# A change to a kernel

A Trainium2 kernel in Tile. Each change is traced through the code before it is run; then its result is given, and at the end why.

## The inputs

From the reference program:

~~~python
D_MODEL = 1024
BATCH = 1
SEQ = 512
DEPTH = 2
GRID_W = 64
CTX_LEN = 256
MLA_HEADS = 8
MLA_NOPE = 64
MLA_ROPE = 32
MLA_V = 64
MLA_QK = MLA_NOPE + MLA_ROPE
MLA_WIDTH = MLA_HEADS * MLA_V
Q_RANK = 256
KV_RANK = 128
SC_WIDTH = 256
SC_K = 3
CF_WIDTH = 256
CF_K = 31
D_MIX = MLA_WIDTH + SC_WIDTH + CF_WIDTH
IN_SPLITS = (Q_RANK, KV_RANK, MLA_ROPE, MLA_WIDTH, SC_WIDTH, SC_WIDTH, SC_WIDTH, SC_WIDTH, 2 * CF_WIDTH, CF_WIDTH)
D_IN = Q_RANK + KV_RANK + MLA_ROPE + MLA_WIDTH + 4 * SC_WIDTH + 3 * CF_WIDTH
ROPE_THETA = 10000.0
Q_BLOCK = 128
EPS = 1e-6
LN_EPS = 1e-5
DEPTH_2 = 1
HEAD_DIM = 64
N_HEADS_DIL = 8
N_HEADS_FOX = 8
D_DIL = N_HEADS_DIL * HEAD_DIM
D_FOX = N_HEADS_FOX * HEAD_DIM
D_MIX_2 = D_DIL + D_FOX
D_IN_2 = 3 * D_DIL + 3 * D_FOX + N_HEADS_FOX
DILATED_BRANCHES = ((128, 1), (512, 4), (2048, 16))
SEG = 128
BLOCK_Q = 128
N_BUCKETS = 32
MAX_DISTANCE = 2048
N_GROUPS = 4
EXPERTS_PER_GROUP = 8
N_EXPERTS = N_GROUPS * EXPERTS_PER_GROUP
D_EXPERT = 256
def setup_inputs(seed=0):
    out = dict(first_inputs(seed))
    for name, value in second_inputs(seed + 1).items():
        if name != "x":
            out[name + "_2"] = value
    return out
def setup_inputs(seed=0):
    import zlib
    import numpy as np
    out = dict(_drawn_inputs(seed))
    spreads = {}
    factors = {'q_norm_w': 8.0,
     'kv_norm_w': 5.466,
     'q_head_norm_w': 8.0,
     'k_head_norm_w': 8.0,
     'cf_conv_b': 3.1,
     'cf_ln_w': 4.962,
     'cf_ln_b': 4.354,
     'cf_pw_b': 3.43,
     'out_norm_dil_2': 4.054,
     'out_norm_fox_2': 3.52,
     'ffn_norm_2': 3.076,
     'b_router_group_2': 8.0,
     'b_router_expert_2': 8.0,
     'final_norm_2': 2.739}
    for name, (base, spread) in spreads.items():
        noise = np.random.default_rng([zlib.crc32(name.encode()), seed]).standard_normal(out[name].shape)
        drawn = base * np.exp(spread * noise) if base else spread * noise
        out[name] = __import__('jax').numpy.asarray(drawn.astype(out[name].dtype))
    for name, factor in factors.items():
        out[name] = (out[name] * factor).astype(out[name].dtype)
    return out
~~~

## The kernel

This version passes the check below. Parts that the changes do not touch are left out, as marked.

~~~python
import math
from contextlib import ExitStack
import numpy as np
import concourse.bass as bass
import concourse.tile as tile
from concourse import mybir
from concourse.masks import make_identity
F32 = mybir.dt.float32
F32R = mybir.dt.float32r
I32 = mybir.dt.int32
U32 = mybir.dt.uint32
AF = mybir.ActivationFunctionType
OP = mybir.AluOpType
AX = mybir.AxisListType
D = 1024
T = 512
TC = 256
N_IN = 2720
N_IN2 = 3080
H = 8
NE = 32
DE = 256
EPS = 1e-6
LN_EPS = 1e-5
SM1 = 96 ** -0.5
UNIT = 1040
EV1 = (1, 0)
EV2 = (1, 0)
EVV = (1, 0)
PTC = 3
PS2 = (3, 2, 2)
FV = (0, 0, 0, 1)
FT = ((0, 2, 1), (2, 3, 3), (3, 4, 3))
HB = 2
def host_constants():
    f = np.float32
    rows = T // 64
    pr = np.repeat(np.arange(rows, dtype=f), 64)
    pc = np.tile(np.arange(64, dtype=f), rows)
    inv = (f(10000.0) ** (-np.arange(8, dtype=f) / f(8))).astype(f)
    ang = np.concatenate([pr[:, None] * inv, pc[:, None] * inv], axis=-1).astype(f)
    cos, sin = np.cos(ang).astype(f), np.sin(ang).astype(f)
    rope = np.stack([np.concatenate([cos, cos], -1), np.concatenate([sin, sin], -1)], 1)
    d = np.arange(1024) - 512
    dist = np.maximum(d, 0)
    d32 = np.maximum(dist, 1).astype(f)
    large = 16 + (np.log(d32 / f(16)) / f(math.log(2048 / 16)) * f(16)).astype(np.int32)
    bucket = np.where(dist < 16, dist, np.minimum(large, 31))
    n = (d <= 128).astype(int) + (d % 4 == 0) + (d % 16 == 0)
    ok = (d >= 0) & (n > 0)
    onehot = np.zeros((33, 1024), f)
    onehot[bucket, np.arange(1024)] = 1.0
    onehot[32] = np.where(ok, np.log(np.maximum(n, 1)), -1e30)
    onehot = onehot[:, ::-1].copy()
    return {"k_rope": rope.reshape(T, 64).astype(f), "k_bucket": onehot}
class Fill:
    def __init__(self, gens):
        self.gens, self.ready, self.debt = list(gens), [], 0.0
    def run(self, cost):
        self.debt += cost
        while self.debt > 0 and (self.gens or self.ready):
            while len(self.ready) < 3 and self.gens:
                g = self.gens.pop(0)
                next(g)
                self.ready.append(g)
            c = next(self.ready[0], None)
            if c is None:
                self.ready.pop(0)
            else:
                self.debt -= c
    def level(self):
        self.debt = min(self.debt, 2.0)
TA, TB, PB, LNS = 3, 2, 4, 0.75
FP = (0.9, 0.9)
FF = (0.3, 0.2, 0.3)
PTB = 3
# ... lines 77 to 88 stand in the diff
HACT = (2, 3)
OORD = (4, 5, 0, 1, 6, 7, 2, 3)
class K:
    def __init__(self, tc, I, out, dbg=None):
        self.tc, self.nc, self.I, self.out, self.dbg = tc, tc.nc, I, out, dbg or {}
        self.es = ExitStack()
        self.nlo = 0
        self.single = False
    def pool(self, name, side=None, space=None, reuse="tile"):
        kw = {}
        if side:
            kw["side"] = side
        if space is not None:
            kw["space"] = space
        if space is not bass.MemoryType.DRAM:
            kw["reuse_waits"] = reuse
        return self.tc.alloc_tile_pool(name=name, bufs=1, **kw)
    def setup(self):
        nc = self.nc
        self.cp = self.pool("const")
        self.wp = self.pool("wpool")
        self.ps = self.pool("psum", space=bass.MemoryType.PSUM)
        self.dr = self.pool("dram", space=bass.MemoryType.DRAM)
        self.sp = self.pool("small")
        cp = self.cp
        self.ident = cp.tile([128, 128], F32, name="ident")
        make_identity(nc, self.ident)
        self.identr = cp.tile([128, 128], F32R, name="identr")
        nc.vector.tensor_copy(self.identr, self.ident)
        self.ones = cp.tile([128, 128], F32, name="ones")
        nc.vector.memset(self.ones, 1.0 / 256)
    def pa(self, name="pa"):
        return self.ps.tile([128, 1024], F32, name=name, tag="A", bufs=2)
    def second_banks(self):
        self.ps.release()
        self.ps = self.pool("psum2", space=bass.MemoryType.PSUM)
        self.single = True
    def pb(self, name="pb"):
        return self.ps.tile([128, 512], F32, name=name, tag="A", bufs=PS2[0]) if self.single else self.pa(name)[:, :512]
    def ph(self, name="ph"):
        if self.single:
            return self.pb(name), self.pb(name)
        p = self.pa(name)
        return p[:, :512], p[:, 512:]
    def pt(self, name="ptr"):
        return self.ps.tile([128, 512], F32, name=name, tag="T", bufs=PS2[1] if self.single else 2)
    def pc(self, name="pc"):
        return self.ps.tile([128, 512], F32, name=name, tag="C", bufs=PS2[2] if self.single else 1)
    def po(self, name="po"):
        return self.ps.tile([128, 512], F32, name=name, tag="O", bufs=1)
    def p1(self, name="p1"):
        self.np1 = getattr(self, "np1", 0) + 1
        return self.po(name) if self.np1 % 2 else self.pc(name)
    def lo_engine(self, w=None):
        nc = self.nc
        self.nlo += 1
        return nc.vector
    def split(self, hi, lo, src, eng=None):
        nc = self.nc
        nc.scalar.activation(hi, src, AF.Copy)
        return (eng or nc.vector).tensor_tensor(lo, src, hi.bitcast(F32), op=OP.subtract)
    def evac(self, out, src, pat):
        self.nev = getattr(self, "nev", 0) + 1
        if pat[self.nev % len(pat)]:
            self.nc.scalar.activation(out, src, AF.Copy)
        else:
            self.nc.vector.tensor_copy(out, src)
    def wraw(self, src, ring=None):
        raw = (ring or self.wp).tile([128, UNIT], F32, name="wraw", tag="raw", bufs=8 if ring else 4)
        r3 = raw[:, :1024].rearrange("p (a b) -> p a b", a=2)
        self.nc.sync.dma_start(r3, src)
        return r3
    def wunit(self, src, shape, q=None, eng=None, pool=None, tag=None, ring=None, later=None):
        nc, wp = self.nc, ring or self.wp
        n = int(np.prod(shape[1:]))
        P = shape[0]
        raw = wp.tile([128, UNIT], F32, name="wraw", tag="raw", bufs=8 if ring else 4)
        if pool is not None:
            hi = pool.tile([128, n], F32R, name="whi", tag=tag + "h", bufs=1)
            lo = pool.tile([128, n], F32R, name="wlo", tag=tag + "l", bufs=1)
# ... lines 169 to 189 left out
    def rsq(self, out, src, scale, eps, pool=None):
# ... lines 191 to 195 left out
        V.tensor_scalar(h, src, -0.5 * scale, -0.5 * eps, op0=OP.mult, op1=OP.add)
# ... lines 197 to 205 left out
    def vectors(self, vp, first):
        nc, I, cp = self.nc, self.I, self.cp
        rows = lambda a: a.rearrange("(j p) -> j p", p=128)
# ... lines 209 to 224 left out
        if first:
            v = load("vec0", [rows(I[n][l]) for n in ("b_mod", "norm_w") for l in range(2)])
# ... lines 227 to 230 left out
        v = [load("vec3", [rows(I[n][0]) for n in ("attn_norm_2", "out_norm_dil_2", "out_norm_fox_2", "ffn_norm_2")])]
        for l in range(2):
            v.append(load(f"vec{l + 1}", [I["cf_conv_w"][l].rearrange("k (i p) -> (k i) p", p=128),
                                          I["sc_conv_w"][l].rearrange("k (i p) -> (k i) p", p=128)] +
                          [rows(I[n][l]) for n in ("cf_conv_b", "cf_ln_w", "cf_ln_b", "cf_pw_b")] +
# ... lines 236 to 248 left out
    def cond(self):
# ... lines 250 to 254 left out
        nc.scalar.activation(th, cc, AF.Tanh, scale=0.5)
# ... lines 256 to 260 left out
    def mod_part(self, l, part, pool, bank, ring=None):
# ... lines 262 to 264 left out
        def piece(s, j):
# ... lines 266 to 277 left out
            if j == 6:
                rows = pool.tile([128, 256], F32, name="mrow", tag="mrow", bufs=2)
                nc.scalar.activation(rows, p[:, :256], AF.Copy)
                p = self.pt("pcol")[:, :256]
                for k in range(2):
                    nc.tensor.transpose(p[:, k * 128:(k + 1) * 128], rows[:, k * 128:(k + 1) * 128], self.ident)
# ... lines 284 to 293 left out
    def mod_gate(self, l, outs):
        nc = self.nc
        for s, o in enumerate(outs):
            for hf in range(2):
# ... lines 298 to 302 left out
                nc.scalar.activation(o[:, hf * 512:(hf + 1) * 512], p, AF.Copy)
# ... lines 304 to 314 left out
    def make_h(self, pool, tiles, hT, col, sc, sh):
        nc = self.nc
        for q in range(2):
# ... lines 318 to 323 left out
            for k in range(4):
                c = q * 4 + k
                if k in HACT:
                    nc.scalar.activation(hf[:, k, :], p[:, k, :], AF.Identity, scale=sc[:, c:c + 1],
# ... lines 328 to 334 left out
            nc.scalar.activation(hi, hf, AF.Copy)
            nc.vector.tensor_tensor(lo, hf, hi.bitcast(F32), op=OP.subtract)
            yield
    def turn_h(self, pair):
        nc = self.nc
        for q in range(2):
# ... lines 341 to 346 left out
            if q:
                nc.scalar.activation(o, p, AF.Copy)
            else:
                nc.vector.tensor_copy(o, p)
    def scale_h(self, pair, hT, col, sc, sh):
        nc = self.nc
        for q in range(2):
# ... lines 354 to 359 left out
            nc.scalar.activation(hi, f, AF.Copy)
# ... lines 361 to 364 left out
    def latents(self, l, hT, wl, ts):
# ... lines 366 to 369 left out
        for a, t in enumerate(ts):
# ... lines 371 to 378 left out
            nc.scalar.activation(L[:, c0:416], p[:, :n], AF.Copy)
            sq = tr.tile([128, 768], F32, name="sq", tag="sq", bufs=2)
            if doq:
                nc.scalar.activation(sq[:, :256], L[:, 0:256], AF.Square, scale=0.5 ** 0.5, accum_out=ss[:, 0, a:a + 1])
# ... lines 383 to 391 left out
    def layer(self, l, hT, wl):
# ... lines 393 to 437 left out
        def gate2(g):
            def evac(p, c, n):
                nc.scalar.activation(g[:, c:c + n], p, AF.Tanh, scale=0.5)
# ... lines 441 to 448 left out
        def cf_a(i):
# ... lines 450 to 454 left out
            def evac(p, c, n):
                nc.scalar.activation(z[:, zo[c] + 15:zo[c] + 15 + n], p, AF.Copy)
            yield from cm(1952 + i * 128, evac, self.p1)
        def cf_g(i):
            z, th = zs[i], tmp("thc")
            def evac(p, c, n):
                nc.scalar.activation(th[:, c:c + n], p, AF.Tanh, scale=0.5)
# ... lines 462 to 480 left out
        def sc_in(i):
# ... lines 482 to 486 left out
            def evac(p, c, n):
                o = 514 if c else 1
                nc.scalar.activation(u[:, o:o + n], p, AF.Copy)
# ... lines 490 to 515 left out
        def norm_conv():
# ... lines 517 to 542 left out
            for i in range(2):
                nc.vector.tensor_tensor(d[i], d[i], prs[:, :NTOK], op=OP.mult)
                th = za[i][:, :NTOK]
                nc.scalar.activation(th, d[i], AF.Tanh, scale=lnh[:, 0, i:i + 1], bias=lnh[:, 1, i:i + 1])
                nc.vector.tensor_scalar(d[i], d[i], lnw[:, i:i + 1], lnb[:, i:i + 1], op0=OP.mult, op1=OP.add)
                nc.vector.scalar_tensor_tensor(d[i], th, 1.0, d[i], op0=OP.add, op1=OP.mult)
            for i in range(2):
                yield
                y = za[i]
                for c, n in ((0, 512), (512, 256)):
# ... lines 553 to 557 left out
                    nc.scalar.activation(y[:, c:c + n], p, AF.Identity, scale=0.25, bias=pwh[:, i:i + 1])
# ... lines 559 to 561 left out
        parts = {}
        parts[0] = self.qkv_cT(0, *lat[0][:2], tr, qnw, kvnw, last)
        for t in range(len(lat), 6, 2):
            self.latents(l, hT, wl, (t, t + 1))
        for t in range(6):
            if t < 5:
                parts[t + 1] = self.qkv_cT(t + 1, *lat[t + 1][:2], tr, qnw, kvnw, last)
            self.qkv_tile(l, t, lat[t][0], lat[t][2], parts[t], tr, qtm, ktm, vtm, tabs, last)
# ... lines 570 to 652 left out
    def rowscale(self, v, n, scale, eps):
        nc, sp = self.nc, self.sp
        rs = sp.tile([128, 8], F32, name="rsf", bufs=1)
        self.rsq(rs[:, :n], v, scale, eps)
# ... lines 657 to 675 left out
    def qkv_tile(self, l, t, L, kss, cT, tr, qtm, ktm, vtm, tabs, last):
# ... lines 677 to 688 left out
        nc.scalar.activation(kt[:, :, 0:64], pkv[:, :, 0:64], AF.Copy)
        nc.scalar.activation(vs, pkv[:, :, 64:128], AF.Copy)
        nc.sync.dma_start(vtm[t].rearrange("p (h n) -> p h n", h=8), vs)
        if doq:
# ... lines 693 to 697 left out
            nc.scalar.activation(qt, pq[:, :768].rearrange("p (h n) -> p h n", h=8), AF.Copy)
# ... lines 699 to 733 left out
    def mla_prep(self, h, ap, qtm, ktm, vtm, qk, last):
# ... lines 735 to 745 left out
        def pieces():
            for nm, raw, t0, t1, jj in todo:
# ... lines 748 to 752 left out
                c = slice(t0 * 128, t1 * 128)
                pp = p[:96, :(t1 - t0) * 128]
                nc.scalar.activation(hi[:, c], pp, AF.Copy, scale=w)
# ... lines 756 to 758 left out
    def mla_scores(self, qkv, g, ap):
# ... lines 760 to 763 left out
        for t in (2 * g, 2 * g + 1):
# ... lines 765 to 769 left out
            S = pS[:, :768 - k0]
            P = ap.tile([128, 768], F32, name="P", tag="P", bufs=PB)[:, :768 - k0]
            nm = sp.tile([128, 1], F32, name="nm", bufs=4)
            nc.vector.tensor_reduce(nm, S, axis=AX.X, op=OP.max, negate=True)
            nc.vector.tensor_scalar(nm, nm, SM1, None, op0=OP.mult)
            l = sp.tile([128, 1], F32, name="ll", bufs=4)
            nc.scalar.activation(P, S, AF.Exp, bias=nm, scale=SM1, accum_out=l)
# ... lines 777 to 780 left out
    def mla_out(self, h, g, qkv, Ps, ap, oa):
# ... lines 782 to 814 left out
        nc.scalar.activation(t, pO[64:128], AF.Copy)
# ... lines 816 to 983 left out
    def values(self, half, ts, hT, vst, z=None):
# ... lines 985 to 991 left out
        parts = ((0, 256), (256, 520)) if half else ((0, 512),)
        for t in ts:
            ps = self.ph("pv2") if half else (self.pb("pv2"),)
            for i, (c0, c1) in enumerate(parts):
# ... lines 996 to 1008 left out
    def second_attention(self, hT):
# ... lines 1010 to 1034 left out
        nc.scalar.activation(e, e, AF.Exp, scale=-1.0)
# ... lines 1036 to 1045 left out
        cs = bp.tile([8, 512], F32, name="cs")
        nc.vector.tensor_scalar(cs, p[:8], -1.0, None, op0=OP.mult)
        cd = self.dr.tile([8, 512], F32, name="cd")
        nc.sync.dma_start(cd, cs)
        qk = [[None, None] for _ in range(8)]
        def proj(g, a):
# ... lines 1052 to 1061 left out
            nc.scalar.activation(hi, p, AF.Copy, scale=s)
# ... lines 1063 to 1083 left out
        def pair(g, o):
# ... lines 1085 to 1089 left out
            nc.scalar.activation(hi, o, AF.Copy, scale=w)
# ... lines 1091 to 1147 left out
    def head_scores(self, g, e, qk, cd):
# ... lines 1149 to 1161 left out
        p2, p3, p1 = (self.pb("pS2") for _ in range(3))
# ... lines 1163 to 1182 left out
    def head_out(self, g, e, Ps, vst, oh):
# ... lines 1184 to 1196 left out
        def pv(j, x):
            r = slice(0, 64) if j in (0, 3) else slice(64, 128)
# ... lines 1199 to 1211 left out
        nc.scalar.activation(o[:, 128:], pO[64:128, 128:], AF.Copy)
        nc.scalar.activation(o[:, :128], pO[0:64, :128], AF.Copy)
        nc.vector.tensor_tensor(o[:, 128:], pO[0:64, 128:], o[:, 128:], op=OP.add)
    def second_out(self):
# ... lines 1216 to 1221 left out
        self.wsl = self.ep.tile([128, 32 + NX], F32, name="wsl")
        self.scat = self.ep.tile([128, 32 + NX], U32, name="scat")
        self.tok = self.ep.tile([128, 32 + NX], U32, name="tok")
        self.exinfo = self.ep.tile([1, 1 + NX], I32, name="exinfo")
        self.order = self.ep.tile([1, NE - AH], I32, name="order")
# ... lines 1227 to 1231 left out
        def tile(t):
# ... lines 1233 to 1256 left out
            nc.scalar.activation(h3, x.rearrange("p (c k) -> p k c", k=8), AF.Copy, scale=rs)
# ... lines 1258 to 1279 left out
        R["before"] = c.tile([128, 128], F32R, name="before")
        V.tensor_scalar(R["before"], jp, 0.0, None, op0=OP.is_gt)
# ... lines 1282 to 1324 left out
        nc.tensor.matmul(pr[:, 0:32], R["before"], both[:, t], start=(t == 0), stop=True)
# ... lines 1326 to 1333 left out
    def tables_of(self, pos, c0, n, c, name):
# ... lines 1335 to 1340 left out
        i = V.tensor_tensor(self.tok[:, c0:c0 + n], pf, ez, op=OP.add)
        V.tensor_copy(self.scat[:, c0:c0 + n], pf)
        return i
    def weights_of(self, w, c0, n):
        self.nc.vector.tensor_scalar(self.wsl[:, c0:c0 + n], w, 0.5, None, op0=OP.mult)
    def route_weights(self, c):
# ... lines 1347 to 1368 left out
        ws = c.tile([128, NE - AH], F32, name="wsort")
        self.take(ws, R["wpos"][:, AH:])
        self.weights_of(ws, AH, NE - AH)
    def route_end(self):
# ... lines 1373 to 1376 left out
        self.wd = [self.ex_wd(self.ws[2][e]) for e in range(WH)]
    def sort_experts(self, c):
        nc, R = self.nc, self.R
        V = nc.vector
        n = NE - AH
        big = lambda name: c.tile([128, 1024], F32, name=name, tag="ys", bufs=4)[:, :n * n].rearrange("p (a b) -> p a b", a=n)
# ... lines 1383 to 1400 left out
        take(o, R["io"][:, AH:NE])
        V.tensor_copy(self.order, o[0:1])
        ps = c.tile([128, n], F32, name="psort")
        take(ps, R["pos"][:, AH:NE])
        self.tables_of(ps, AH, n, c, "s")
    def route_extra(self, c):
# ... lines 1407 to 1409 left out
        cap = c.tile([128, 32], F32, name="cap")
        V.memset(cap[:, :AH], 128.0)
        k = cap[:, AH:]
        V.memset(k, float(TIERS[-1][1]))
        for (lim, x), (_, y) in zip(TIERS, TIERS[1:]):
            f = c.tile([128, NE - AH], F32, name="tier", tag="tier", bufs=2)
# ... lines 1416 to 1418 left out
        V.tensor_tensor(over, R["run"], cap, op=OP.subtract)
# ... lines 1420 to 1440 left out
        V.tensor_tensor(x, oh, cap[:, None, None, :].to_broadcast([128, 4, 2, 32]), op=OP.mult)
# ... lines 1442 to 1477 left out
        for w in (g, u):
            v = w.rearrange("(p k) n -> p k n", k=8)
            for j in range(2):
                if i % 5 == 4:
                    r = self.wp.tile([128, UNIT], F32, name="wraw", tag="raw", bufs=4)[:, :1024]
                    r = r.rearrange("p (k n) -> p k n", k=4)
                else:
                    r = self.eraw("eraw", 4, 256)
                nc.sync.dma_start(r, v[:, 4 * j:4 * j + 4, :])
                gu.append(r)
                yield
    def ex_load(self, i, g, u):
        gu = []
        for _ in self.ex_loads(i, g, u, gu):
            pass
        return gu
    def ex_wd(self, d):
        wd = []
        for k in range(2):
            t = self.wp.tile([128, UNIT], F32R, name="w" + "hl"[k], tag=("whi", "wlo")[k], bufs=4).bitcast(F32)[:, :1024]
            self.nc.sync.dma_start(t, d[k * 128:(k + 1) * 128, :])
            wd.append(t)
        return wd
    def turn8(self, out, x, n=128, early=False):
        nc = self.nc
        if n <= 64:
            p = self.pt("pturn").rearrange("p (k n) -> p k n", k=8)[:, :, :n]
            ps = [p[:, 0:4], p[:, 4:8]]
        else:
            ps = [p.rearrange("p (k n) -> p k n", k=4)[:, :, :n] for p in self.ph("pturn")]
        for k in range(8):
            nc.tensor.transpose(ps[k // 4][:, k % 4, :], x[:n, k * 128:(k + 1) * 128], self.ident[:n, :n])
        nc.scalar.activation(out[:, 0:4], ps[0], AF.Copy)
        if early:
            nc.scalar.activation(out[:, 4:8], ps[1], AF.Copy)
        else:
            nc.vector.tensor_copy(out[:, 4:8], ps[1])
    def ex_x(self, tokcol, xg, mp, n=128, early=False):
        nc = self.nc
        nc.gpsimd.indirect_dma_start(out=xg[:n], out_offset=None, in_=self.h2d[:, :],
                                     in_offset=bass.IndirectOffsetOnAxis(ap=tokcol[:n], axis=0),
                                     bounds_check=511, oob_is_err=False)
        m = 128 if n > 64 else 64
        x = mp.tile([128, 8, 128], F32, name="exT", tag="exT", bufs=2)[:, :, :m]
        self.turn8(x, xg, m, early)
        return x
    def ex_gu(self, gu, x, mp):
        p = self.pc("pgu").rearrange("p (s c n) -> p s c n", s=2, c=2)
        for s in range(2):
            for c in range(2):
                for k in range(8):
                    self.last = self.nc.tensor.matmul(p[:, s, c, :], gu[2 * s + k // 4][:, k % 4, c * 128:(c + 1) * 128],
                                                      x[:, k, :], start=(k == 0), stop=(k == 7))
        return self.ex_act(p, mp)
    def ex_half(self, gu, x, mp):
        p = self.pc("pgu")
        for s in range(2):
            for k in range(8):
                r = slice(k % 2 * 64, k % 2 * 64 + 64)
                self.nc.tensor.matmul(p[r, s * 256:s * 256 + 256], x[:, k, :], gu[2 * s + k // 4][:, k % 4, :],
                                      start=(k < 2), stop=(k > 5))
        g = mp.tile([128, 512], F32, name="eg", tag="eg", bufs=2)
        self.nc.scalar.activation(g, p, AF.Copy)
        return g
    def ex_fold(self, g, mp):
        p = self.pt("pfold")[:, :256].rearrange("p (s c n) -> p s c n", s=2, c=2)
        for s in range(2):
            for c in range(2):
                j = (2 * s + c) * 128
                self.nc.tensor.matmul(p[:, s, c, :], g[:, j:j + 128], self.fold, start=True, stop=True)
        return self.ex_act(p, mp)
    def ex_act(self, p, mp):
        nc = self.nc
        h = mp.tile([128, 2, 128], F32, name="eh", tag="eh", bufs=3)[:, :, :p.shape[3]]
        nc.scalar.activation(h, p[:, 0], AF.Tanh, scale=0.5)
        nc.vector.scalar_tensor_tensor(h, h, 1.0, p[:, 0], op0=OP.add, op1=OP.mult)
        nc.vector.tensor_tensor(h, p[:, 1], h, op=OP.mult)
        return h
    def ex_down(self, wd, h, py):
        for s in range(2):
# ... lines 1558 to 1577 stand in the diff
            self.nc.scalar.activation(hi, p, AF.Copy, scale=w)
            self.nc.vector.scalar_tensor_tensor(lo, p, w, hi.bitcast(F32), op0=OP.mult, op1=OP.subtract)
    def ex_scatter(self, ys, scatcol, n=128):
        return self.nc.gpsimd.indirect_dma_start(out=self.yd[:, :],
                                                 out_offset=bass.IndirectOffsetOnAxis(ap=scatcol[:n], axis=0),
                                                 in_=ys, in_offset=None, bounds_check=1023, oob_is_err=False)
    def ex_select(self, sel, tokcol, b, n, mp):
        f = mp.tile([128, 1], F32, name="tokf", tag="tokf", bufs=2)[:n]
        self.nc.vector.tensor_copy(f, tokcol[:n])
        for t in range(4):
            self.nc.vector.tensor_scalar(sel[b:b + n, t * 128:(t + 1) * 128], self.R["io"][:n], 128.0 * t, f,
                                         op0=OP.add, op1=OP.is_equal)
    def ex_add(self, sel, parts, t):
        for p, c in zip(self.ph("psel"), (slice(0, 512), slice(512, 1024))):
            for k in range(2):
                self.nc.tensor.matmul(p, sel[:, t * 128:(t + 1) * 128], parts[k][:, c], start=(k == 0), stop=(k == 1))
            x = self.xk[:, t, c]
            self.nc.vector.tensor_tensor(x, p, x, op=OP.add)
    def finish(self, add):
        nc = self.nc
        raw = self.eraw
        fs = raw("fs")[:, :8].rearrange("p (a t) -> p a t", a=2)
        os = []
        for t in range(4):
            add(t)
            x = self.xk[:, t, :]
            o = raw("fo")
            nc.scalar.activation(o, x, AF.Square, accum_out=fs[:, 0, t:t + 1])
            if not FV[t]:
                nc.gpsimd.tensor_tensor(o, x, self.fin, op=OP.mult)
            os.append(o)
            for a, b, at in FT:
                if at != t:
                    continue
                self.rsq(fs[:, 1, a:b], fs[:, 0, a:b], 1.0 / D, EPS)
                for u in range(a, b):
                    o, rs = os[u], fs[:, 1, u:u + 1]
                    if FV[u]:
                        nc.vector.scalar_tensor_tensor(o, self.xk[:, u, :], rs, self.fin, op0=OP.mult, op1=OP.mult)
                    else:
                        nc.scalar.activation(o, o, AF.Copy, scale=rs)
                    nc.sync.dma_start(self.out[0, u * 128:(u + 1) * 128, :], o)
    def moe(self):
        nc, I, sp, tc = self.nc, self.I, self.sp, self.tc
        xk = self.xk
        mp = self.pool("moe")
        xgs = [mp.tile([128, 1024], F32, name=f"xg{i}") for i in range(2)]
        for x in xgs:
            nc.gpsimd.memset(x, 0.0)
        ws, sc = self.ws, []
        U, Dn, X, Hs, at = dict(enumerate(self.ahead)), dict(enumerate(self.wd)), {}, {}, {}
        cap = [128 if e < AH else next(c for n, c in TIERS if e - AH < n) for e in range(NE)]
        def w_of(i, e):
            if e < AH:
                return ws[i][e]
            if e not in at:
                at[e] = nc.values_load(self.order[0:1, e - AH:e - AH + 1], engines=[mybir.EngineType.SP], min_val=AH,
                                       max_val=NE - 1)
            return ws[i][bass.ds(at[e], 1)].rearrange("o a b -> (o a) b")
        def load(e):
            if e + WH < NE:
                Dn[e + WH] = self.ex_wd(w_of(2, e + WH))
            if e + AH < NE:
                U[e + AH] = self.ex_load(e + AH, w_of(0, e + AH), w_of(1, e + AH))
        def xin(e):
            if e < NE:
                X[e] = self.ex_x(self.tok[:, e:e + 1], xgs[e % 2], mp, cap[e], e < 2)
        xin(0)
        with tc.issue_after(self.tabled.ins):
            self.sort_experts(mp)
        self.fold = mp.tile([128, 64], F32, name="fold")
        for i in range(2):
            nc.vector.tensor_copy(self.fold[64 * i:64 * i + 64], self.ident[64 * i:64 * i + 64, 64 * i:64 * i + 64])
        G = {}
        def gu(e):
            if cap[e] > 64:
                Hs[e] = self.ex_gu(U[e], X[e], mp)
            else:
                G[e] = self.ex_half(U[e], X[e], mp)
        def fold(e):
            if cap[e] <= 64:
                Hs[e] = self.ex_fold(G[e], mp)
        def scatter(e):
            ys = mp.tile([128, 1024], F32, name="ys", tag="ys", bufs=4)[:cap[e]]
            self.ex_rows(Dn[e], Hs[e], self.wsl[:, e:e + 1], ys, cap[e])
            st = self.ex_scatter(ys, self.scat[:, e:e + 1], cap[e])
            for o in sc:
                tc.declare_no_dep(st.ins, o.ins, reason="each pair has a row of its own")
# ... lines 1666 to 1683 stand in the diff
                for k in range(2):
                    y = B[t, k] = self.eraw("yb")
                    nc.sync.dma_start(y, self.yd[k * 512 + t * 128:k * 512 + t * 128 + 128, :])
            for k in range(2):
                if t:
                    BE[k](nc).tensor_tensor(xk[:, t - 1, :], xk[:, t - 1, :], B[t - 1, k], op=OP.add)
        gu(0)
        xin(1)
        with tc.issue_after(self.last.ins):
            self.route_weights(mp)
        for e in range(NE):
            load(e)
# ... lines 1696 to 1712 stand in the diff
        self.overflow(mp, xgs[0])
        mp.release()
        self.rp.release()
        self.ep.release()
        self.ring[1].release()
        self.ring[0].release()
        self.xp.release()
    def overflow(self, mp, xg):
        nc, I, tc = self.nc, self.I, self.tc
        n = nc.values_load(self.exinfo[0:1, 0:1], min_val=0, max_val=NX - 1)
        with tc.For_i(0, n, 1) as j:
            e = nc.values_load(self.exinfo[0:1, bass.ds(j + 1, 1)], engines=[mybir.EngineType.SP], min_val=0, max_val=NE - 1)
            cols = mp.tile([128, 1], U32, name="ovc", tag="ovc", bufs=1)
            nc.vector.tensor_copy(cols, self.tok[:, bass.ds(j + 32, 1)])
            wc = mp.tile([128, 1], F32, name="ovw", tag="ovw", bufs=1)
            nc.vector.tensor_copy(wc, self.wsl[:, bass.ds(j + 32, 1)])
            ws = [I[f"w_expert_{m}_2"][0][bass.ds(e, 1)].rearrange("o a b -> (o a) b") for m in ("gate", "up", "down")]
            gu, wd = self.ex_load(0, *ws[:2]), self.ex_wd(ws[2])
            x = self.ex_x(cols, xg, mp)
            sel = mp.tile([128, 512], F32R, name="selx")
            self.ex_select(sel, cols, 0, 128, mp)
            py = self.ph("pye")
            self.ex_down(wd, self.ex_gu(gu, x, mp), py)
            parts = [self.eraw("yp").bitcast(F32R) for _ in range(2)]
            self.ex_parts(py, wc, parts)
            self.finish(lambda t: self.ex_add(sel, parts, t))
    def run(self):
        self.setup()
        hT = self.first_block()
        self.second_attention(hT)
        self.second_out()
        self.moe()
        for q in (self.sp, self.dr, self.ps, self.wp, self.cp):
            q.release()
def _run_b2(self, x1):
    nc = self.nc
    self.setup()
    self.tables()
    cp = self.cp
    self.x2d = x1.rearrange("(t p) d -> t p d", p=128)
    self.xp = self.pool("x2", side="right")
    self.hpool = self.pool("h2", side="right")
    hT = [self.hpool.tile([128, 8, 512], F32R, name=f"hT2{k}") for k in "hl"]
    sp0 = self.pool("start")
    v = self.vectors(sp0, False)
    for o, i in next(v):
        nc.sync.dma_start(o, i)
    next(v, None)
    an = self.an
    xt = [sp0.tile([128, 1024], F32, name=f"x0_{t}") for t in range(4)]
    for t in range(4):
        nc.sync.dma_start(xt[t], self.x2d[t])
    for q in range(2):
        self.norm_x(sp0, xt[2 * q:2 * q + 2])
        for _ in self.make_h(sp0, xt[2 * q:2 * q + 2], hT, q * 256, an, None):
            pass
    sp0.release()
    self.second_start(hT)
    self.second_attention(hT)
    self.second_out()
    xk = self.xk
    if "x2" in self.dbg:
        nc.sync.dma_start(self.dbg["x2"].rearrange("(t p) d -> p t d", p=128), xk)
    self.moe()
    for q in (self.sp, self.dr, self.ps, self.wp, self.cp):
        q.release()
K.run_b2 = _run_b2
def body(tc, I, out):
    K(tc, I, out).run()
_INS = ["x", "c", "ctx", "c_ctx", "norm_w", "w_mod", "b_mod", "w_in", "q_norm_w", "w_uq", "kv_norm_w", "w_ukv",
        "q_head_norm_w", "k_head_norm_w", "sc_conv_w", "cf_conv_w", "cf_conv_b", "cf_ln_w", "cf_ln_b", "cf_pw_w",
        "cf_pw_b", "w_out", "w_in_2", "b_forget_2", "attn_norm_2", "out_norm_dil_2", "out_norm_fox_2", "w_out_2",
        "ffn_norm_2", "w_router_group_2", "b_router_group_2", "w_router_expert_2", "b_router_expert_2",
        "w_expert_gate_2", "w_expert_up_2", "w_expert_down_2", "rel_bias_2", "final_norm_2"]
def extra_inputs():
    return host_constants()
def kernel(**inputs):
    import concourse.bacc as bacc
    from concourse.bass_utils import run_bass_kernel_spmd
    nc = bacc.Bacc("TRN2", target_bir_lowering=False, num_devices=1)
# ... lines 1793 to 1803 left out
~~~

## The check

Each version is built for the chip and then run in the instruction-level simulator with its race detector on. The run must end, and the outputs must be finite and agree with the reference within bounds. A version can fail by a data race, a semaphore race, a deadlock, NaN or inf, wrong values, a read of memory that it has not written, or a refusal by the build. The simulator fills memory that was never written with NaN and refuses most reads of bytes that still belong to an earlier tile. Tile gives a tile its slot at its first write; tiles of one tag take their slots in the order in which the code first writes them, while other ready work may be reordered; a deadlock over slots is found when the kernel is built. The race detector takes semaphore waits and drains, with what follows from them, as order. Queue order serves between TensorE's matmuls and transposes, except in the row-tile case below; on another engine it does not order a compute instruction's write after an earlier compute instruction's read, whatever the distance. It also counts as data races, when nothing orders them, two engines on one PSUM bank and 32-partition quadrant, reads included; two matmuls from different row tiles of one tiling mode into one bank and quadrant; and two Pool instructions in which different Q7 cores both read or both write the same 16 partitions, the cores being counted from each operand's start partition. A wait on an engine's compute instruction covers its earlier compute instructions. Most reads of SBUF or PSUM bytes last written under another tensor's name are refused, padding included.

## Change 1, to the kernel above

~~~diff
--- before.py
+++ after.py
@@ -77,12 +77,12 @@
 FA, FB = 1.2, 2.4
 AH = 5
 WH = 3
-TIERS = ((3, 128), (5, 96), (12, 64), (15, 48), (32, 32))
+TIERS = ((3, 128), (5, 96), (15, 64), (32, 32))
 NX = 16
-SX = 20
+SX = 10
 EL = 3
 SO = ((0, 0, 0, 1, 1, 1, 0, 2, 2, 2, 1, 0), (3, 0, 3, 1, 3, 2, 3, 1, 2, 3, 2, 3))
-RB = 1
+RB = 12
 BE = (lambda nc: nc.vector, lambda nc: nc.vector)
 LWP = 16
 SR = (1.2, 0.9, 0.9)
@@ -1558,20 +1558,19 @@
             for k in range(2):
                 self.nc.tensor.matmul(py[s], h[:, k, :], wd[k][:, s * 512:(s + 1) * 512], start=(k == 0), stop=(k == 1))
     def ex_rows(self, wd, h, w, ys, n):
-        nc = self.nc
         py = self.ph("pye")
         w = w[:n]
         cs = (slice(0, 512), slice(512, 1024))
-        if n > 64:
-            self.ex_down(wd, h, py)
-            nc.scalar.activation(ys[:, cs[0]], py[0][:n], AF.Copy, scale=w)
-            nc.vector.tensor_scalar(ys[:, cs[1]], py[1][:n], w, None, op0=OP.mult)
-            return
-        for p, c in zip(py, cs):
-            for k in range(2):
-                nc.tensor.matmul(p[64 * k:64 * k + 64], h[:, k, :], wd[k][:, c], start=True, stop=True)
-            nc.scalar.activation(ys[:, c], p[64:64 + n], AF.Copy, scale=w)
-            nc.vector.scalar_tensor_tensor(ys[:, c], p[:n], w, ys[:, c], op0=OP.mult, op1=OP.add)
+        self.ex_down(wd, h, py)
+        self.nc.scalar.activation(ys[:, cs[0]], py[0][:n], AF.Copy, scale=w)
+        self.nc.vector.tensor_scalar(ys[:, cs[1]], py[1][:n], w, None, op0=OP.mult)
+    def ex_few(self, wd, h, n):
+        p = self.pb("pyf")
+        py = [p[64 * s:64 * s + n] for s in range(2)]
+        for k in range(2):
+            for s in range(2):
+                self.nc.tensor.matmul(py[s], h[:, k, :n], wd[k][:, s * 512:(s + 1) * 512], start=(k == 0), stop=(k == 1))
+        return py
     def ex_parts(self, py, w, parts):
         for p, c in zip(py, (slice(0, 512), slice(512, 1024))):
             hi, lo = (x[:, c] for x in parts)
@@ -1666,18 +1665,16 @@
             sc.append(st)
         S = {}
         def stack(e):
-            j = (e - SX) % 4
-            b = 32 * j
-            if j == 0:
+            n = cap[e]
+            b = (e - SX) % (128 // n) * n
+            if b == 0:
                 S["sel"] = mp.tile([128, 512], F32R, name="sel", tag="sel", bufs=2)
                 S["w"] = mp.tile([128, 1], F32, name="w4", tag="w4", bufs=2)
                 S["parts"] = [mp.tile([128, 1024], F32, name="ys", tag="ys", bufs=4).bitcast(F32R) for _ in range(2)]
-            r = slice(b, b + 32)
-            nc.vector.tensor_copy(S["w"][r], self.wsl[0:32, e:e + 1])
-            self.ex_select(S["sel"], self.tok[:, e:e + 1], b, 32, mp)
-            py = [p[r] for p in self.ph("pye")]
-            self.ex_down(Dn[e], Hs[e][:, :, :32], py)
-            self.ex_parts(py, S["w"][r], [p[r] for p in S["parts"]])
+            r = slice(b, b + n)
+            self.ex_select(S["sel"], self.tok[:, e:e + 1], b, n, mp)
+            self.ex_parts(self.ex_few(Dn[e], Hs[e], n), self.wsl[:n, e:e + 1], [p[r] for p in S["parts"]])
+            return b + n == 128
         B = {}
         def back(t):
             if t < 4:
@@ -1696,17 +1693,18 @@
             xin(e + 2)
             if e + 1 < NE:
                 gu(e + 1)
+            full = False
             if e < SX:
                 scatter(e)
             else:
-                stack(e)
+                full = stack(e)
             if e + 1 < NE:
                 fold(e + 1)
             if e == 1:
                 self.route_extra(mp)
-            if SX + RB <= e <= SX + RB + 4:
-                back(e - SX - RB)
-            if e >= SX and (e - SX) % 4 == 3 and e + 1 < NE:
+            if RB <= e <= RB + 4:
+                back(e - RB)
+            if full and e + 1 < NE:
                 for t in range(4):
                     self.ex_add(S["sel"], S["parts"], t)
         self.finish(lambda t: self.ex_add(S["sel"], S["parts"], t))
~~~

### Trace

1. The diff, hunk by hunk.
- Constants: `TIERS` loses the 48 tier and 64 now runs to index 15; `SX` goes 20 to 10; `RB` goes 1 to 12.
- `ex_rows`: the `n > 64` form becomes the only one, and the half-array path is removed.
- `ex_few` is new: one tag "A" bank, `p[64 * s:64 * s + n]`, four matmuls.
- `stack`: `b` is computed from `n = cap[e]`, `S["w"]` is allocated but no longer filled, the weight is `self.wsl[:n, e:e + 1]`, and it returns `b + n == 128`.
- Main loop: `full` gates `ex_add`, and `back` runs at `RB <= e <= RB + 4`.

2. Caps. `cap` is 128 for e < 5. For later experts it takes the first tier with `e - AH < n`: e = 5..7 give 128, e = 8, 9 give 96, e = 10..19 give 64, and e = 20..31 give 32. `scatter` now serves e = 0..9, whose caps are 128 and 96. The removed path of `ex_rows` served n <= 64, so no caller needs it any more. `ex_down` writes `py[s]` over all of `h`; `gu` uses `ex_gu` for cap > 64, so `h` has 128 columns and `py[0][:n]` lies inside it. The new `TIERS` gives at least the old capacity at every index (64 instead of 48 at indices 12 to 14), so `route_extra` gets no smaller table from its printed loop.

3. `ex_few`, trip e = 10, n = 64. `cap[10] <= 64` leads to `ex_half` and `ex_fold`, whose result has `p.shape[3]` = 256 / 4 = 64, so `h[:, k, :n]` is in range for 64 and for 32. The outputs are partitions 0..63 and 64..127 of one bank (0..31 and 64..95 for n = 32), 512 fp32 columns, exactly 2 KiB. Two accumulation groups are open at once: could the second start clear the first's bits? The Trainium skill's PSUM page says the clear covers the bank times the quadrants written; quadrants 0-1 and 2-3 are disjoint, so both sums survive. All contractions have K = 128, so different row tiles do not arise.

4. `ex_parts` operands. The ScalarE copy reads PSUM at partition 64s, takes its scale at partition 0 and writes at `b`. The old `ex_rows` paired `p[64:64 + n]` with a scale at 0 as well, so that mix is printed in the passing version. The VectorE `scalar_tensor_tensor(lo, p, w, hi.bitcast(F32), ...)` is newer: the SBUF scalar `w` starts at partition 0 while the SBUF input `hi` starts at `b`, which is 64 for e = 11. The removed `tensor_copy(S["w"][r], ...)` had aligned the two. The Trainium skill's VectorE page says the compiler back end refuses this instruction form when SBUF inputs, pointer scalar included, start at different partitions; it also describes how the chip runs a scalar from another quadrant, by holding the next instruction. No printed line shows whether the builder here applies that back-end test. It remains an open build risk.

5. `stack`, first trips. e = 10: `(0) % 2 * 64` = 0, new `sel`, `w4` and two `ys` tiles. e = 11: `1 % 2 * 64` = 64, returns True. `ex_add` then reads all 128 rows of `sel` and of both parts, and each row has been written by `ex_select` or `ex_parts`. The pairs (12,13), (14,15), (16,17) and (18,19) run alike, five full groups.
`S["w"]` is never written and never read, so it needs no data.

6. The change of tier, e = 20, n = 32. `e - SX` = 10, `128 // n` = 4, 10 % 4 = 2, so `b` = 64. Does a new group start? `if b == 0` is false, so `S["sel"]` and `S["parts"]` are still those of experts 18 and 19. Expert 20 overwrites rows 64..95; e = 21 has 11 % 4 = 3, `b` = 96, and returns True. `ex_add` runs again with rows 0..63 still holding expert 18's selection and results. The line `x, p, x, op=OP.add` adds expert 18 a second time. That is a finite wrong value wherever expert 18 holds a routed token.

7. Following the same count to the end. e = 22: 12 % 4 = 0, a new group; 22..25 fill it and e = 25 gives b = 96. e = 26..29 fill the next. e = 30: 20 % 4 = 0, new `sel` and new `ys` tiles, rows 0..31. e = 31: b = 32, rows 32..63, and it returns False. Nothing writes rows 64..127 of this last `sel` or of the last two `parts`.

8. Who reads them? After the loop `self.finish(lambda t: self.ex_add(S["sel"], S["parts"], t))` issues `matmul(p, sel[:, t * 128:(t + 1) * 128], parts[k][:, c], ...)` over all 128 partitions. The `sel` tag has two slots and this tile is the eighth first written: five at 64 plus the groups at 22, 26 and 30. Its slot was last written under an earlier `sel` tile's name. The upper `ys` rows likewise belong to earlier tiles of that tag. Could a memset cover them? None is printed in `stack`, `ex_select` or `ex_parts`. The read is therefore of another tile's bytes, on every schedule and independent of data.

9. The moved `back`. It now runs at e = 12..16, and the last `scatter` is e = 9. The reads of `self.yd` follow the scatters in program order, and Tile tracks that dependency. Rows for pairs that are stacked rather than scattered depend on lines left out, as they did for the old stacked experts. `B` has two live tiles per trip, released in the next, while `ex_load` still runs to e = 26; the old place, e = 21..25, also overlapped those loads. The ring's slot count is left out, but every allocation follows the users of older ones in code order, so no cycle shows.

10. Slots of tag "ys". A group takes two of four; the scatters end at e = 9, and each group's readers come before the group after it. No wait needs a later instruction.

11. Weighing. The read of 64 unwritten rows in the final `ex_add` is certain from the constants alone. Expert 18's double addition comes earlier in the run, but is judged only by comparing outputs, which a refused read forestalls. A build refusal over the scalar's start partition would come first if the builder makes that test, which is unsettled. The forecast is a refused read of memory that still belongs to an earlier tile.

Verdict before the run: it reads memory that it has not written, or goes out of bounds (chance of passing: 3 in 100).

### Result

The version read memory that it had not written, or went out of bounds.

~~~text
RuntimeError: Attempt to read data for sbuf tensor sel_13882 (id: 1926) accessed memory that's potentially conflicting with
  - sel_13265 (line 1671, 
~~~

## Trying a fix

Steps 7 and 8 found this: `sel_13882` is the half-filled last `sel`, and `sel_13265`, allocated at line 1671, an earlier tile of its tag. The message is cut there. Counting `b` from expert 0 aligns both tiers, also curing step 6's double addition.

~~~diff
--- before.py
+++ after.py
@@ -1667,5 +1667,5 @@
         def stack(e):
             n = cap[e]
-            b = (e - SX) % (128 // n) * n
+            b = e % (128 // n) * n
             if b == 0:
                 S["sel"] = mp.tile([128, 512], F32R, name="sel", tag="sel", bufs=2)
~~~

Expert 10 starts at row 0 and 19 ends a pair; expert 20 is a multiple of 4, so 20..31 make three full groups, the last closed by `finish`. Every `sel` and `parts` row is then written before `ex_add`. Slot use stays at two `ys` tiles per group and eight groups. What remains is the values, which the refused read kept from being compared, and a race around the moved `back`; both look small. Chance of passing: 86 in 100.

The patched version passed the check.

The run confirms that groups aligned with both tiers satisfy the check; the patched version was not run on a chip. The patch cures the fault: each `sel` and each pair of `parts` has all 128 rows written before `ex_add`. It adds no wait and gives up no part of the change. The formula holds because experts 10 and 20 each start a group under `e % (128 // n)`; a different tier boundary could break it.

## Why change 1 failed

A full-height matmul in `ex_add` contracts over all 128 rows, so before it runs every row of both operands has to be written in its own tile, and a row without data of the present group has to hold zeros in one operand and finite data in the other. Without such zeros, the rows of each group have to fill the 128 exactly, also across a change of row count and in the last group; from 64 to 32 rows, the offset `(e - SX) % (128 // n) * n` does so only where the new count's groups also start at the index of the change. The rule comes from the printed `ex_add` and the build-up of `b`.

Before the change every stacked expert had cap 32, and the twelve of them, from `SX` = 20, made three full groups.

A chip would be harmed (not run): the matmul would use stale rows, and expert 18's rows are added twice by the code itself.

The trace in hindsight. One reason in step 9 is false: "every allocation follows the users of older ones in code order" does not hold, since `back(t)` allocates and loads `B[t, k]` before the adds that read `B[t - 1, k]`, and `load(e)` takes tiles for `U[e + AH]` while those of nearer experts still wait for their matmuls. That no cycle arises is borne out by the patched version, which keeps `back` and the loads as they are. Steps 6 to 8 decided it and hold. Step 4's doubt is settled for this kernel's build: the program reached the simulator, and the patched version keeps `self.wsl[:n, e:e + 1]` and passes. Step 9 rested in part on left-out lines, the ring's slot count and the `yd` rows of stacked experts.

To carry over. When experts of different row counts are packed into 128-row groups, run the offset by hand at each change of size and at the last group, and check that every full-height matmul reads only rows its own tile has written, and that no expert's rows are added twice.
